# A change to a kernel

A Trainium2 kernel in Tile for eight cores. Each change is traced through the code before it is run; then its result is given, and at the end why.

## The inputs

From the reference program:

~~~python
D_MODEL = 1024
BATCH = 1
SEQ = 256
DEPTH = 2
N_Q_HEADS = 8
N_KV_HEADS = 2
GQA_GROUP = N_Q_HEADS // N_KV_HEADS
HEAD_DIM = 64
WINDOW = 128
WIN_BLOCK = 128
ROPE_THETA = 10000.0
MASK_VALUE = -1e30
HGRN_HEADS = 4
HGRN_KEY_DIM = 128
HGRN_VAL_DIM = 128
HGRN_CHUNK = 16
LOGF_MIN = -4.0
LB_FLOOR = 1e-30
N_GROUPS = 4
EXPERTS_PER_GROUP = 8
N_EXPERTS = N_GROUPS * EXPERTS_PER_GROUP
TOP_K = 2
D_EXPERT = 512
MOE_BLOCK = 128
NORM_EPS = 1e-6
ATTN_Q_W = N_Q_HEADS * HEAD_DIM
ATTN_KV_W = N_KV_HEADS * HEAD_DIM
HGRN_F_W = HGRN_HEADS * HGRN_KEY_DIM
HGRN_V_W = HGRN_HEADS * HGRN_VAL_DIM
SPLIT_SIZES = (ATTN_Q_W, ATTN_KV_W, ATTN_KV_W,
               HGRN_F_W, HGRN_F_W, HGRN_F_W, HGRN_V_W, HGRN_V_W,
               D_MODEL, D_MODEL)
IN_WIDTH = sum(SPLIT_SIZES)
kernel_name = "hybrid_swa_hgrn2_hmoe_encoder"
_drawn_inputs = setup_float32
def setup_float32(seed: int = 0) -> dict:
    key = jax.random.key(0)
    ks = jax.random.split(key, 18)
    f32 = jnp.float32
    nrm = lambda k, shape, scale: jax.random.normal(k, shape, f32) * scale
    return {
        "x": nrm(ks[0], (BATCH, SEQ, D_MODEL), 1.0),
        "attn_norm_g": 1.0 + nrm(ks[1], (DEPTH, D_MODEL), 0.02),
        "w_in": nrm(ks[2], (DEPTH, D_MODEL, IN_WIDTH), D_MODEL ** -0.5),
        "sink_logits": nrm(ks[3], (DEPTH, N_Q_HEADS), 0.5),
        "hgrn_lb_table": nrm(ks[4], (DEPTH, 2, HGRN_F_W), 0.5),
        "hgrn_norm_g": 1.0 + nrm(ks[5], (DEPTH, HGRN_V_W), 0.02),
        "w_up_attn": nrm(ks[6], (DEPTH, ATTN_Q_W, D_MODEL), ATTN_Q_W ** -0.5),
        "w_up_hgrn": nrm(ks[7], (DEPTH, HGRN_V_W, D_MODEL), HGRN_V_W ** -0.5),
        "w_out": nrm(ks[8], (DEPTH, D_MODEL, D_MODEL), D_MODEL ** -0.5),
        "ffn_norm_g": 1.0 + nrm(ks[9], (DEPTH, D_MODEL), 0.02),
        "w_router_group": nrm(ks[10], (DEPTH, D_MODEL, N_GROUPS), D_MODEL ** -0.5),
        "b_router_group": nrm(ks[11], (DEPTH, N_GROUPS), 0.01),
        "w_router_expert": nrm(ks[12], (DEPTH, N_GROUPS, D_MODEL, EXPERTS_PER_GROUP), D_MODEL ** -0.5),
        "b_router_expert": nrm(ks[13], (DEPTH, N_GROUPS, EXPERTS_PER_GROUP), 0.01),
        "w_expert_gate": nrm(ks[14], (DEPTH, N_EXPERTS, D_MODEL, D_EXPERT), D_MODEL ** -0.5),
        "w_expert_up": nrm(ks[15], (DEPTH, N_EXPERTS, D_MODEL, D_EXPERT), D_MODEL ** -0.5),
        "w_expert_down": nrm(ks[16], (DEPTH, N_EXPERTS, D_EXPERT, D_MODEL), D_EXPERT ** -0.5),
        "final_norm_g": 1.0 + nrm(ks[17], (D_MODEL,), 0.02),
    }
def setup_float32(seed=0):
    import zlib
    import numpy as np
    out = dict(_drawn_inputs(seed))
    spreads = {}
    factors = {'sink_logits': 8.0,
     'hgrn_norm_g': 3.063,
     'b_router_expert': 4.183,
     'final_norm_g': 8.206,
     'b_router_group': 2.853}
    for name, (base, spread) in spreads.items():
        noise = np.random.default_rng([zlib.crc32(name.encode()), seed]).standard_normal(out[name].shape)
        drawn = base * np.exp(spread * noise) if base else spread * noise
        out[name] = __import__('jax').numpy.asarray(drawn.astype(out[name].dtype))
    for name, factor in factors.items():
        out[name] = (out[name] * factor).astype(out[name].dtype)
    return out
def setup_inputs():
    return {k: jnp.asarray(v).astype(jnp.bfloat16) for k, v in setup_float32(0).items()}
~~~

## The kernel

This version passes the check below. Parts that the changes do not touch are left out, as marked.

~~~python
import contextlib
import ml_dtypes
import numpy as np
from concourse import bass, mybir
AF = mybir.ActivationFunctionType
OP = mybir.AluOpType
AX = mybir.AxisListType
BF = mybir.dt.bfloat16
F32 = mybir.dt.float32
HF = mybir.dt.float16
U16 = mybir.dt.uint16
ALL = ("core_a", "core_b", "hbm")
GROUPS = [list(range(8))]
DEPTH = 2
CAP = 64
EPS = 1e-6
NEG = -1e30
def input_shard_spec():
    return {
        "sink_logits": (None, ALL),
        "hgrn_lb_table": (None, None, ("core_a", "core_b")),
        "hgrn_norm_g": (None, ALL),
        "w_up_attn": (None, None, ALL),
        "w_up_hgrn": (None, None, ALL),
        "w_out": (None, ALL, None),
        "w_expert_gate": (None, ALL, None, None),
        "w_expert_up": (None, ALL, None, None),
        "w_expert_down": (None, ALL, None, None),
    }
def _consts():
    p = np.arange(128)
    parts = {}
# ... lines 33 to 63 left out
    offs, cols, n = {}, [], 0
# ... lines 65 to 70 left out
def kernel(tc, ins, outs):
    nc = tc.nc
    V, S, PE, GP, SY = nc.vector, nc.scalar, nc.tensor, nc.gpsimd, nc.sync
# ... lines 74 to 76 left out
    with contextlib.ExitStack() as st:
# ... lines 78 to 81 left out
        def T(shape, dt, name):
            return one.tile(list(shape), dt, name=name)
        def L(shape, dt, name):
            return phase[0].tile(list(shape), dt, name=name)
        def PS(dt=F32):
            return psum.tile([128, 512 if dt == F32 else 1024], dt, name="ps")
        chain = []
        def wdma(o, i, depth=4):
            d = SY.dma_start(out=o, in_=i)
            if len(chain) >= depth:
                tc.add_manual_dep(
                    d.ins,
                    chain[-depth].ins.name,
                    mybir.DependencyInfo(mybir.DependencyClass.Sync, mybir.DependencyReason.DATA),
                    reason="short weight queue",
                )
            chain.append(d)
        first = st.enter_context(contextlib.ExitStack())
        phase[0] = first.enter_context(tc.sbuf_pool(name="mx0", bufs=1, reuse_waits="tile"))
        xf = L([128, 2, 1024], HF, "ysend")[:].bitcast(BF)
        for a in range(2):
            SY.dma_start(out=xf[:, a, :], in_=ins["x"][0, 128 * a : 128 * a + 128, :])
        cst = T([128, cn], HF, "cst")
        S.dma_start(out=cst[:], in_=cdram[:, :])
        pid = SY.partition_id()
        def C(name):
            o, n = coff[name]
            return cst[:, o : o + n]
        def CB(name):
            return C(name).bitcast(BF)
        small = T([16, 128], BF, "small")
        V.memset(small[:], 0.0)
        S.dma_start(out=small[0:8, :], in_=ins["attn_norm_g"][0].rearrange("(k p) -> k p", p=128))
        S.dma_start(out=small[8:12, :], in_=ins["hgrn_lb_table"].rearrange("l d p -> (l d) p"))
        S.dma_start(out=small[12:14, 64:128], in_=ins["hgrn_norm_g"][:, :])
        win, wup, wout, wr, we = [], [], [], [], []
        def load_mixer(l):
            w = T([128, 8, 960], BF, "win")
            src = ins["w_in"][l].rearrange("(k p) f -> p k f", p=128)
            off = [
                (256, 128, 1280 + (pid // 2) * 128),
                (384, 128, 1792 + (pid // 2) * 128),
                (128, 128, 768 + (pid // 2) * 128),
                (0, 64, pid * 64),
                (64, 64, 512 + (pid // 4) * 64),
                (512, 64, 640 + (pid // 4) * 64),
                (576, 64, 2304 + pid * 64),
                (640, 64, 2816 + pid * 64),
                (704, 128, 3328 + pid * 128),
                (832, 128, 4352 + pid * 128),
            ]
            for o, n, s in off:
                wdma(w[:, :, o : o + n], src[:, :, bass.ds(s, n)])
            u = T([128, 8, 128], BF, "wup")
            wdma(u[0:64], ins["w_up_attn"][l].rearrange("(r p) f -> p r f", p=64))
            wdma(u[64:128], ins["w_up_hgrn"][l].rearrange("(r p) f -> p r f", p=64))
            o = T([128, 1024], BF, "wout")
            wdma(o[:], ins["w_out"][l])
            win.append(w)
            wup.append(u)
            wout.append(o)
        def load_router(l):
            rg = T([128, 4, 2, 4], BF, "wrg")
            re = T([128, 4, 4, 2, 8], BF, "wre")
            wdma(
                rg[:].rearrange("p g c f -> p g (c f)"),
                ins["w_router_group"][l].rearrange("(g p c) f -> p g (c f)", g=4, c=2),
            )
            wdma(
                re[:].rearrange("p e g c f -> p (e g) (c f)"),
                ins["w_router_expert"][l].rearrange("e (g p c) f -> p (e g) (c f)", g=4, c=2),
            )
            rf = T([128, 4, 2, 36], F32, "wrf")
            gl = gc[:, l].rearrange("p c g -> p g c").unsqueeze(3)
            GP.tensor_tensor(rf[:, :, :, 0:4], rg[:], gl.broadcast_to((128, 4, 2, 4)), OP.mult)
            for e in range(4):
                GP.tensor_tensor(
                    rf[:, :, :, 4 + 8 * e : 12 + 8 * e], re[:, e], gl.broadcast_to((128, 4, 2, 8)), OP.mult
                )
            wr.append(rf)
        def load_experts(l, es):
            for e in es:
                g = wpool.tile([128, 8, 512], BF, name="we")
                u = wpool.tile([128, 8, 512], BF, name="we")
                d = wpool.tile([128, 4, 1024], BF, name="we")
                for t, k in ((g, "w_expert_gate"), (u, "w_expert_up")):
                    s = ins[k][l, e].rearrange("(k p) f -> p k f", p=128)
                    for h in range(2):
                        wdma(t[:, 4 * h : 4 * h + 4, :], s[:, 4 * h : 4 * h + 4, :])
                s = ins["w_expert_down"][l, e].rearrange("(k p) f -> p k f", p=128)
                for h in range(2):
                    wdma(d[:, 2 * h : 2 * h + 2, :], s[:, 2 * h : 2 * h + 2, :])
                we.append((g, u, d))
        load_mixer(0)
        xb = T([128, 256], BF, "xb")
        wdma(xb[:], ins["x"][0][bass.ds(pid * 32, 32), :].rearrange("t (g f) -> g t f", g=4))
        sinkb = T([128, 2], BF, "sinkb")
        wdma(sinkb[:], ins["sink_logits"].rearrange("l o -> o l").broadcast_to((128, 2)))
        rows = T([4, 4, 256], BF, "rows")
        wdma(rows[:, 0, :], ins["attn_norm_g"][1].rearrange("(g f) -> g f", g=4))
        wdma(rows[:, 1:3, :], ins["ffn_norm_g"].rearrange("l (g f) -> g l f", g=4))
        wdma(rows[:, 3, :], ins["final_norm_g"].rearrange("(g f) -> g f", g=4))
        brow = T([32, 2, 36], BF, "brow")
        wdma(brow[:, :, 0:4], ins["b_router_group"][:, :].unsqueeze(0).broadcast_to((32, 2, 4)))
        wdma(brow[:, :, 4:36], ins["b_router_expert"].rearrange("l g e -> l (g e)").unsqueeze(0).broadcast_to((32, 2, 32)))
        mhalf = T([128, 2], F32, "mhalf")
        V.memset(mhalf[:], -0.5)
        def rstd(src, n, cols, name, scale):
            v = L([n, cols], F32, name + "v")
            V.tensor_scalar(v[:], src, scale, EPS, OP.mult, OP.add)
            r = L([n, cols], F32, name + "r")
            GP.tensor_tensor(r[:], v[:], mhalf[0:n, 0:cols], OP.pow)
            return r
        junk = L([128, 8, 260], HF, "mya")[:].rearrange("p a b -> p (a b)")
        junk0, junk1 = junk[:, 0:1024], junk[:, 1024:2048]
        ss0 = L([128, 2], F32, "ss0")
        S.activation(junk0, xf[:, 0, :], AF.Square, accum_out=ss0[:, 0:1])
        V.scalar_tensor_tensor(junk1, xf[:, 1, :], 1.0, xf[:, 1, :], OP.mult, OP.mult, accum_out=ss0[:, 1:2])
        smallT = PS(BF)
        PE.transpose(smallT[:, 0:16], small[0:16, :], CB("identb")[0:16, 0:16])
        sc = T([128, 16], F32, "sc")
        V.tensor_copy(sc[:], smallT[:, 0:16])
        r0 = rstd(ss0[:], 128, 2, "n0", 1.0 / 1024)
        xn0 = L([128, 2, 1024], HF, "yrecv")
        V.tensor_scalar(xn0[:, 0, :], xf[:, 0, :], r0[:, 0:1], None, OP.mult)
        V.tensor_scalar(xn0[:, 1, :], xf[:, 1, :], r0[:, 1:2], None, OP.mult)
        hT0 = L([128, 8, 256], HF, "mhT")
        for k4 in range(2):
            tp = PS(HF)
            for kk_ in range(4):
                k = 4 * k4 + kk_
                for a in range(2):
                    PE.transpose(
                        tp[:, 256 * kk_ + 128 * a : 256 * kk_ + 128 * a + 128],
                        xn0[:, a, 128 * k : 128 * k + 128],
                        C("ident"),
                    )
            for kk_ in range(4):
                k = 4 * k4 + kk_
                if k % 2:
                    S.activation(hT0[:, k, :], tp[:, 256 * kk_ : 256 * kk_ + 256], AF.Copy, scale=sc[:, k : k + 1])
                else:
                    V.tensor_scalar(hT0[:, k, :], tp[:, 256 * kk_ : 256 * kk_ + 256], sc[:, k : k + 1], None, OP.mult)
        identf = T([128, 128], F32, "identf")
        GP.tensor_copy(identf[:], C("ident"))
        samef = T([128, 128], F32, "samef")
        GP.tensor_copy(samef[:], C("same_tok"))
        ones1 = T([128, 1], F32, "ones1")
        GP.memset(ones1[:], 1.0)
        onesb = T([128, 128], HF, "onesb")
        GP.memset(onesb[:], 1.0)
        lbm = T([128, 2], F32, "lbm")
        V.tensor_tensor(lbm[:], sc[:, 8:10], sc[:, 10:12], OP.max)
# ... lines 235 to 247 left out
        fa = T([128, 4], F32, "fa")
        V.tensor_scalar(fa[:], lbv, 1e-30, None, OP.max)
        V.tensor_tensor(fa[:], fa[:], fc[:], OP.add)
        e4 = float(np.exp(-4.0))
        fmin = T([128, 4], F32, "fmin")
        fci = T([128, 4], F32, "fci")
        V.tensor_scalar(fci[:], fc[:], 1e-30, None, OP.max)
        V.reciprocal(fci[:], fci[:])
        V.tensor_scalar(fmin[:], fa[:], -1.0, e4, OP.mult, OP.add)
        V.tensor_tensor(fmin[:], fmin[:], fci[:], OP.mult)
        ka = T([128, 4], F32, "ka")
        V.tensor_scalar(ka[:], fa[:], -0.5, 0.5, OP.mult, OP.add)
        kc = T([128, 4], F32, "kc")
        V.tensor_scalar(kc[:], fc[:], -0.5, None, OP.mult)
        gcol = T([128, 2], F32, "gcol")
        V.tensor_scalar(gcol[:], sc[:, 12:14], 0.5, None, OP.mult)
        kp = [[T([128, 4, 4, 32], BF, "kp%d%d" % (d, a)) for a in range(2)] for d in range(2)]
        for d in range(2):
            for a in range(2):
                GP.memset(kp[d][a][:], 0.0)
        at = [T([128, 2, 128], HF, "at%d" % d) for d in range(2)]
        for d in range(2):
            GP.memset(at[d][:], 0.0)
        xs = T([128, 2, 257], F32, "xs")
        GP.memset(xs[:, :, 0:1], 0.0)
        sinkf = T([128, 2], F32, "sinkf")
        gvec = T([128, 4, 256], BF, "gvec")
        gc = T([128, 2, 2, 4], F32, "gc")
        brf = T([32, 2, 36], F32, "brf")
        xr = T([128, 256], F32, "xr0")
        def late_constants():
            GP.tensor_copy(sinkf[:], sinkb[:])
            GP.tensor_copy(xr[:], xb[:])
            GP.tensor_copy(brf[:], brow[:])
            ps = PS()
            for l in range(2):
                for c in range(2):
                    o = 8 * l + 4 * c
                    PE.matmul(ps[:, o : o + 4], rows[:, 1 + l, c:256:2], CB("identb")[0:4, 0:4], start=True, stop=True)
            V.tensor_copy(gc[:].rearrange("p l c g -> p (l c g)"), ps[:, 0:16])
            for i in range(4):
                ps = PS()
                PE.matmul(ps[:, 0:256], C("grp")[0:4, :], rows[:, i, :], start=True, stop=True)
                S.copy(gvec[:, i, :], ps[:, 0:256])
        def norm_stat(x, name):
            junk = L([128, 256], F32, "junk")
            ss = L([128, 1], F32, name + "ss")
            S.activation(junk[:], x[:], AF.Square, accum_out=ss[:])
            ps = PS()
            PE.matmul(ps[:, 0:1], samef[:], ss[:], start=True, stop=True)
            return rstd(ps[:, 0:1], 128, 1, name, 1.0 / 1024)
        def gather(dst, sends):
            with tc.collective(replica_groups=GROUPS, shared_outs=[dst], sems=1) as cc:
                (sem,) = cc.sems
                inc = 0
                for o, i, kw in sends:
                    inc += cc.remote_dma_broadcast_einops(o, i, remote_sem=sem, **kw)
                cc.wait_inc(sem, inc, acquire=[dst])
        def reduce_tokens(make, x_old, name):
            ys = L([128, 2, 1024], HF, "ysend")
            yr = L([128, 2, 1024], HF, "yrecv")
            for a in range(2):
                for h in range(2):
                    o = ys[:, a, 512 * h : 512 * h + 512]
                    if h == 0:
                        S.copy(o, make(a, h))
                    else:
                        V.tensor_copy(o, make(a, h))
            gather(
                yr[:],
                [(yr[:, a, :], ys[:, a, :], dict(rearrange="R (S p) f -> S (R p) f")) for a in range(2)],
            )
            acc = PS()
# ... lines 321 to 333 left out
        def mixer(l, xr):
            tag = "m"
            w = win[l]
            if l == 0:
                def xk(k):
                    return hT0[:, k, :]
                def xt(k, a, j):
                    return hT0[:, k, 128 * a + 32 * j : 128 * a + 32 * j + 32]
            else:
# ... lines 343 to 350 left out
                hT = L([128, 8, 256], HF, tag + "hT")
                gather(hT[:], [(hT[:], hs[:], dict(repeat="R p f -> S p R f"))])
                hv = hT[:].rearrange("p r (c g q) -> p r c g q", c=2, g=4)
                def xk(k):
                    return hv[:, :, k % 2, k // 2, :]
                def xt(k, a, j):
                    return hv[:, 4 * a + j, k % 2, k // 2, :]
            def proj(dst, c0, n, tp=None):
                for k in range(8):
                    PE.matmul(dst, w[:, k, c0 : c0 + n], xk(k), start=(k == 0), stop=(k == 7), tile_position=tp)
            pz = PS()
            proj(pz[:, 0:256], 256, 128)
            proj(pz[:, 256:512], 384, 128)
            pq = PS()
            proj(pq[:, 0:256], 128, 128)
            pqk = PS()
            proj(pqk[:, 0:256], 0, 128)
            th = L([128, 2, 256], F32, tag + "th")
            S.activation(th[:].rearrange("p a b -> p (a b)"), pz[:, :], AF.Tanh, scale=0.5)
            lf = L([128, 2, 256], F32, tag + "lf")
            kk = L([128, 2, 256], F32, tag + "kk")
            for d in range(2):
                i = 2 * l + d
                V.tensor_scalar(th[:, d, :], th[:, d, :], fmin[:, i : i + 1], None, OP.max)
                GP.tensor_scalar(kk[:, d, :], th[:, d, :], kc[:, i : i + 1], ka[:, i : i + 1], OP.mult, OP.add)
            for d in range(2):
                i = 2 * l + d
                S.activation(lf[:, d, :], th[:, d, :], AF.Ln, scale=fc[:, i : i + 1], bias=fa[:, i : i + 1])
            qc = L([128, 256], HF, tag + "qc")
            qs = L([128, 256], HF, tag + "qs")
# ... lines 381 to 383 left out
            for i, n in enumerate(("q", "k")):
                PE.matmul(pr[0:64, 256 * i : 256 * i + 256], C("sel_" + n), qc[:], start=True, stop=False)
                PE.matmul(pr[0:64, 256 * i : 256 * i + 256], C("rot_" + n), qs[:], start=False, stop=True)
            pvi = PS()
            for a in range(2):
                for k in range(8):
                    for j in range(4):
                        PE.matmul(
# ... lines 392 to 395 left out
                            stop=(k == 7),
                            tile_position=(0, 32 * j),
                        )
            pog = PS()
            proj(pog[64:128, 0:256], 640, 64, (0, 64))
            for d in range(2):
                V.tensor_tensor_scan(
                    xs[:, d, 1:257], ones1[:].broadcast_to((128, 256)), lf[:, d, :], 0.0, OP.mult, OP.add
                )
            tq = L([128, 256], F32, tag + "tq")
            S.activation(tq[:], pq[:, 0:256], AF.Tanh, scale=0.5)
            qh = L([128, 256], F32, tag + "qh")
            dd = L([128, 2, 256], F32, tag + "lf")
            ep = L([128, 2, 256], F32, tag + "ep")
            en = L([128, 2, 256], F32, tag + "en")
            du = L([128, 2, 16], F32, tag + "du")
            eu = L([128, 2, 16], F32, tag + "eu")
            for d in range(2):
                src = xs[:, d, 1:257] if d == 0 else xs[:, d, 0:256]
                mid = xs[:, d, 16:257].rearrange("p (i c) -> p i c", c=1)[:, ::32, :]
                V.tensor_tensor(
                    dd[:, d, :].rearrange("p (i c) -> p i c", c=32),
                    src.rearrange("p (i c) -> p i c", c=32),
                    mid.broadcast_to((128, 8, 32)),
                    OP.subtract,
                )
            GP.tensor_tensor(du[:], xs[:, :, 16:257:16], xs[:, :, 0:256:16], OP.subtract)
            V.scalar_tensor_tensor(qh[:], tq[:], 1.0, pq[:, 0:256], OP.add, OP.mult)
            S.activation(ep[:].rearrange("p a b -> p (a b)"), dd[:].rearrange("p a b -> p (a b)"), AF.Exp)
            S.activation(
                en[:].rearrange("p a b -> p (a b)"), dd[:].rearrange("p a b -> p (a b)"), AF.Exp, scale=-1.0
            )
            S.activation(eu[:], du[:], AF.Exp)
            dx = L([128, 2, 2, 4, 4], F32, tag + "dx")
            dm = L([128, 2, 2, 4], F32, tag + "dm")
            for a in range(2):
                b0 = 128 * a
                mids = xs[:, 0, b0 + 16 : b0 + 128 : 32].unsqueeze(2).broadcast_to((128, 4, 4))
                ends = xs[:, 0, b0 + 32 : b0 + 129 : 32].unsqueeze(1).broadcast_to((128, 4, 4))
                GP.tensor_tensor(dx[:, 0, a], mids, ends, OP.subtract)
                mids = xs[:, 1, b0 + 16 : b0 + 128 : 32].unsqueeze(2).broadcast_to((128, 4, 4))
                beg = xs[:, 1, b0 : b0 + 128 : 32].unsqueeze(1).broadcast_to((128, 4, 4))
# ... lines 438 to 449 left out
            S.activation(
                em[:].rearrange("p d a i -> p (d a i)"), dm[:].rearrange("p d a i -> p (d a i)"), AF.Exp
            )
            qk = L([64, 512], HF, tag + "qk")
            S.copy(qk[:], pr[0:64, :])
            psc = PS()
            for a in range(2):
                PE.matmul(
                    psc[:, 256 * a : 256 * a + 256],
                    qk[:, 128 * a : 128 * a + 128],
                    qk[:, 256:512],
                    start=True,
                    stop=False,
                )
                PE.matmul(
                    psc[:, 128 : 384][:, 128 * a : 128 * a + 128],
                    CB("identb"),
                    CB("bias_win")[:, 128 * a : 128 * a + 128],
                    start=False,
                    stop=True,
                )
            vi = L([128, 2, 128], HF, tag + "vi")
            S.copy(vi[:].rearrange("p a b -> p (a b)"), pvi[:, 0:256])
            def c32(ap):
                return ap.rearrange("p (i c) -> p i c", c=32)
            qm, kx, qx = [], [], []
            for d in range(2):
                eq, ek = (ep, en) if d == 0 else (en, ep)
                q_ = L([128, 256], BF, tag + "qm%d" % d)
                km = L([128, 256], BF, tag + "km%d" % d)
                V.tensor_tensor(km[:], kk[:, d, :], ek[:, d, :], OP.mult)
                V.tensor_tensor(q_[:], qh[:], eq[:, d, :], OP.mult)
                for a in range(2):
                    diag = kp[d][a][:].rearrange("p i j c -> p (i j) c")[:, 0:16:5, :]
                    GP.tensor_copy(diag, c32(km[:, 128 * a : 128 * a + 128]))
                ke = L([128, 256], BF, tag + "ke%d" % d)
                sel = eu[:, d, 1:16:2] if d == 0 else eu[:, d, 0:16:2]
                V.tensor_tensor(c32(ke[:]), c32(km[:]), sel.unsqueeze(2).broadcast_to((128, 8, 32)), OP.mult)
# ... lines 488 to 498 left out
                ks, qsx = (0, 1) if d == 0 else (1, 0)
                kx_ = L([128, 128], BF, tag + "kx%d" % d)
                V.tensor_tensor(
                    c32(kx_[:]),
# ... lines 503 to 505 left out
                )
                qx_ = L([128, 128], BF, tag + "qx%d" % d)
                V.tensor_tensor(
                    c32(qx_[:]),
                    c32(q_[:, 128 * qsx : 128 * qsx + 128]),
                    em[:, d, 1].unsqueeze(2).broadcast_to((128, 4, 32)),
                    OP.mult,
                )
                qm.append(q_)
                kx.append(kx_)
                qx.append(qx_)
            tog = L([128, 256], F32, tag + "tq")
            S.activation(tog[64:128, :], pog[64:128, 0:256], AF.Tanh, scale=0.5)
            sog = L([128, 256], F32, tag + "sog")
            V.scalar_tensor_tensor(sog[64:128, :], tog[64:128, :], 1.0, pog[64:128, 0:256], OP.add, OP.mult)
            ao = L([128, 2, 128], HF, tag + "ao")
            for d in range(2):
                pa = PS()
                for a in range(2):
                    for i in range(4):
                        c0 = 128 * a + 32 * i
                        PE.matmul(
                            pa[:, c0 : c0 + 32],
                            kp[d][a][:, i].rearrange("p j c -> p (j c)"),
                            qm[d][:, c0 : c0 + 32],
                            start=True,
                            stop=True,
                        )
                PE.matmul(pa[:, 256:384], kx[d][:], qx[d][:], start=True, stop=True)
                m = C("le" if d == 0 else "ge").bitcast(U16)
                V.copy_predicated(
                    at[d][:], m.unsqueeze(1).broadcast_to((128, 2, 128)), pa[:, 0:256].rearrange("p (a t) -> p a t", a=2)
                )
                S.copy(ao[:, d, :], pa[:, 256:384])
            po = PS()
            for a in range(2):
                o = po[64:128, 128 * a : 128 * a + 128]
                kw = dict(tile_position=(0, 64))
                PE.matmul(o, vi[:, a, 64:128], at[0][:, a, :], start=True, stop=False, **kw)
                PE.matmul(o, vi[:, a, 64:128], at[1][:, a, :], start=False, stop=False, **kw)
                PE.matmul(o, vi[:, 1 - a, 64:128], ao[:, 1 - a, :], start=False, stop=True, **kw)
            mx = L([128, 2], F32, tag + "mx")
            sc3 = psc[:, :].rearrange("p (a s) -> p a s", a=2)
            V.reduce_max(mx[:], sc3, axis=AX.X)
            nm = L([128, 2], F32, tag + "nm")
            V.tensor_scalar(nm[:], mx[:], sinkf[:, l : l + 1], -1.0, OP.max, OP.mult)
            pf = L([128, 512], HF, tag + "pf")
            den = L([128, 2], F32, tag + "den")
            for a in range(2):
                S.activation(
                    pf[:, 256 * a : 256 * a + 256],
                    sc3[:, a, :],
                    AF.Exp,
                    bias=nm[:, a : a + 1],
                    accum_out=den[:, a : a + 1],
                )
            es = L([128, 2], F32, tag + "es")
            S.activation(es[:], nm[:], AF.Exp, bias=sinkf[:, l : l + 1])
            V.tensor_tensor(den[:], den[:], es[:], OP.add)
            V.reciprocal(den[:], den[:])
            pn = L([128, 512], HF, tag + "pn")
            for a in range(2):
                V.tensor_scalar(
                    pn[:, 256 * a : 256 * a + 256], pf[:, 256 * a : 256 * a + 256], den[:, a : a + 1], None, OP.mult
                )
            ptp = PS(HF)
            for a in range(2):
                for b in range(2):
                    PE.transpose(
                        ptp[:, 256 * b + 128 * a : 256 * b + 128 * a + 128],
                        pn[:, 256 * a + 128 * b : 256 * a + 128 * b + 128],
                        C("ident"),
                    )
            pt = L([128, 512], HF, tag + "pt")
            V.tensor_copy(pt[:], ptp[:, 0:512])
            pya = PS()
            for b in range(2):
                PE.matmul(
                    pya[0:64, 0:256], vi[:, b, 0:64], pt[:, 256 * b : 256 * b + 256], start=(b == 0), stop=(b == 1)
                )
            yp = L([128, 260], HF, tag + "yp")
            S.copy(yp[0:64, 0:256], pya[0:64, 0:256])
            o2 = L([128, 256], BF, tag + "o2")
            S.activation(o2[64:128, :], po[64:128, 0:256], AF.Square)
            V.scalar_tensor_tensor(
                yp[64:128, 0:256], po[64:128, 0:256], gcol[64:128, l : l + 1], sog[64:128, :], OP.mult, OP.mult
            )
            pss = PS()
            for a in range(2):
                PE.matmul(
                    pss[:, a : a + 1], o2[64:128, 128 * a : 128 * a + 128], onesb[64:128, 0:1], start=True, stop=True
                )
            sq = yp[:, 256:260].bitcast(BF)
            V.tensor_copy(sq[:, 0:2], pss[:, 0:2])
            V.tensor_tensor(sq[:, 2:4], pss[:, 0:2], sq[:, 0:2], OP.subtract)
            ya = L([128, 8, 260], HF, tag + "ya")
            gather(ya[:], [(ya[:], yp[:], dict(repeat="R p f -> S p R f"))])
            pg = PS()
            proj(pg[:, 0:256], 704, 128)
            proj(pg[:, 256:512], 832, 128)
            tg = L([128, 2, 256], F32, tag + "th")[:].rearrange("p a b -> p (a b)")
            S.activation(tg, pg[:, :], AF.Tanh, scale=0.5)
            sg = L([128, 2, 256], F32, tag + "kk")[:].rearrange("p a b -> p (a b)")
            V.tensor_scalar(sg, tg, 0.5, 0.5, OP.mult, OP.add)
            ssr = L([128, 2], F32, tag + "ssr")
            V.reduce_sum(ssr[:], ya[:, :, 256:260].bitcast(BF).rearrange("p r (h a) -> p a r h", h=2), axis=AX.XY)
            rs = rstd(ssr[:], 128, 2, tag + "h", 1.0 / 512)
            pua, puh = PS(), PS()
            for r_ in range(8):
                PE.matmul(pua[:, 0:256], wup[l][0:64, r_, :], ya[0:64, r_, 0:256], start=(r_ == 0), stop=(r_ == 7))
                PE.matmul(
                    puh[:, 0:256],
                    wup[l][64:128, r_, :],
                    ya[64:128, r_, 0:256],
                    start=(r_ == 0),
# ... lines 621 to 623 left out
            for a in range(2):
                PE.matmul(
                    prs[:, 128 * a : 128 * a + 128],
                    rs[:, a : a + 1].broadcast_to((128, 128)),
                    identf[:],
                    start=True,
                    stop=True,
                )
            gh = L([128, 256], F32, tag + "sog")
            m1 = L([128, 256], F32, tag + "m1")
            m2 = L([128, 256], F32, tag + "m2")
            mg = L([128, 256], HF, tag + "mg")
            V.tensor_tensor(m1[:], pua[:, 0:256], sg[:, 0:256], OP.mult)
            V.tensor_tensor(gh[:], prs[:, 0:256], sg[:, 256:512], OP.mult)
            V.tensor_tensor(m2[:], puh[:, 0:256], gh[:], OP.mult)
# ... lines 639 to 643 left out
            )
            def make(a, h):
                ps = PS()
                PE.matmul(
                    ps[:, :], mg[:, 128 * a : 128 * a + 128], wout[l][:, 512 * h : 512 * h + 512], start=True, stop=True
                )
                return ps[:, :]
            return reduce_tokens(make, xr, "xr1")
        def moe(l, xr):
            tag = "e"
            tp = PS()
# ... lines 655 to 761 left out
            for e2_ in range(2):
# ... lines 763 to 785 left out
                for h in range(2):
                    py = PS()
                    for f in range(4):
                        for i in range(2):
                            d = we[4 * l + 2 * e2_ + i][2]
                            PE.matmul(
# ... lines 792 to 795 left out
                                stop=(f == 3),
                                tile_position=(0, 64 * i),
                            )
                    if h == 0:
                        S.copy(yy[:, 512 * h : 512 * h + 512], py[:, :])
                    else:
                        V.tensor_copy(yy[:, 512 * h : 512 * h + 512], py[:, :])
            def make(a, h):
                ps = PS()
                for b in range(2):
                    PE.matmul(
                        ps[:, :],
                        wtT[:, b, a, :],
                        ysb[b][:, 512 * h : 512 * h + 512],
                        start=(b == 0),
                        stop=(b == 1),
                    )
                return ps[:, :]
            return reduce_tokens(make, xr, "xr0")
        for l in range(DEPTH):
            if l == 0:
                load_experts(0, [0])
                late_constants()
                load_router(0)
                load_experts(0, [1, 2, 3])
                xr = mixer(l, xr)
                load_mixer(1)
                load_router(1)
                load_experts(1, range(4))
# ... lines 825 to 830 left out
        with tc.sbuf_pool(name="fin", bufs=1, reuse_waits="tile") as phase[0]:
            r = norm_stat(xr, "fin")
            fb = L([128, 256], BF, "fb")
            V.scalar_tensor_tensor(fb[:], xr[:], r[:], gvec[:, 3, :], OP.mult, OP.mult)
            fall = L([128, 8, 256], BF, "fall")
            gather(fall[:], [(fall[:], fb[:], dict(repeat="R p f -> S p R f"))])
            ov = out[0].rearrange("(r q) (g f) -> g q r f", q=32, g=4)
            for g in range(4):
                (SY if g % 2 == 0 else S).dma_start(out=ov[g], in_=fall[32 * g : 32 * g + 32, :, :])
~~~

## The check

Each version is built for the chip and then run in the instruction-level simulator with its race detector on. The run must end, and the outputs must be finite and agree with the reference within bounds. A version can fail by a data race, a semaphore race, a deadlock, NaN or inf, wrong values, a read of memory that it has not written, or a refusal by the build. The simulator fills memory that was never written with NaN and refuses most reads of bytes that still belong to an earlier tile. Tile gives a tile its slot at its first write; tiles of one tag take their slots in the order in which the code first writes them, while other ready work may be reordered; a deadlock over slots is found when the kernel is built.

## Change 1, to the kernel above

~~~diff
--- before.py
+++ after.py
@@ -114,7 +114,7 @@
         S.dma_start(out=small[0:8, :], in_=ins["attn_norm_g"][0].rearrange("(k p) -> k p", p=128))
         S.dma_start(out=small[8:12, :], in_=ins["hgrn_lb_table"].rearrange("l d p -> (l d) p"))
         S.dma_start(out=small[12:14, 64:128], in_=ins["hgrn_norm_g"][:, :])
-        win, wup, wout, wr, we = [], [], [], [], []
+        win, wup, wout, wr, we, rw = [], [], [], [], [], []
         def load_mixer(l):
             w = T([128, 8, 960], BF, "win")
             src = ins["w_in"][l].rearrange("(k p) f -> p k f", p=128)
@@ -151,6 +151,9 @@
                 re[:].rearrange("p e g c f -> p (e g) (c f)"),
                 ins["w_router_expert"][l].rearrange("e (g p c) f -> p (e g) (c f)", g=4, c=2),
             )
+            rw.append((rg, re))
+        def prep_router(l):
+            rg, re = rw[l]
             rf = T([128, 4, 2, 36], F32, "wrf")
             gl = gc[:, l].rearrange("p c g -> p g c").unsqueeze(3)
             GP.tensor_tensor(rf[:, :, :, 0:4], rg[:], gl.broadcast_to((128, 4, 2, 4)), OP.mult)
@@ -164,13 +167,11 @@
                 g = wpool.tile([128, 8, 512], BF, name="we")
                 u = wpool.tile([128, 8, 512], BF, name="we")
                 d = wpool.tile([128, 4, 1024], BF, name="we")
-                for t, k in ((g, "w_expert_gate"), (u, "w_expert_up")):
+                for t, k in ((g, "w_expert_gate"), (u, "w_expert_up"), (d, "w_expert_down")):
                     s = ins[k][l, e].rearrange("(k p) f -> p k f", p=128)
-                    for h in range(2):
-                        wdma(t[:, 4 * h : 4 * h + 4, :], s[:, 4 * h : 4 * h + 4, :])
-                s = ins["w_expert_down"][l, e].rearrange("(k p) f -> p k f", p=128)
-                for h in range(2):
-                    wdma(d[:, 2 * h : 2 * h + 2, :], s[:, 2 * h : 2 * h + 2, :])
+                    n = t.shape[1] // 4
+                    for h in range(4):
+                        wdma(t[:, n * h : n * h + n, :], s[:, n * h : n * h + n, :])
                 we.append((g, u, d))
         load_mixer(0)
         xb = T([128, 256], BF, "xb")
@@ -186,11 +187,9 @@
         wdma(brow[:, :, 4:36], ins["b_router_expert"].rearrange("l g e -> l (g e)").unsqueeze(0).broadcast_to((32, 2, 32)))
         mhalf = T([128, 2], F32, "mhalf")
         V.memset(mhalf[:], -0.5)
-        def rstd(src, n, cols, name, scale):
-            v = L([n, cols], F32, name + "v")
-            V.tensor_scalar(v[:], src, scale, EPS, OP.mult, OP.add)
+        def rstd(src, n, cols, name, count):
             r = L([n, cols], F32, name + "r")
-            GP.tensor_tensor(r[:], v[:], mhalf[0:n, 0:cols], OP.pow)
+            GP.scalar_tensor_tensor(r[:], src, count * EPS, mhalf[0:n, 0:cols], OP.add, OP.pow)
             return r
         junk = L([128, 8, 260], HF, "mya")[:].rearrange("p a b -> p (a b)")
         junk0, junk1 = junk[:, 0:1024], junk[:, 1024:2048]
@@ -201,10 +200,10 @@
         PE.transpose(smallT[:, 0:16], small[0:16, :], CB("identb")[0:16, 0:16])
         sc = T([128, 16], F32, "sc")
         V.tensor_copy(sc[:], smallT[:, 0:16])
-        r0 = rstd(ss0[:], 128, 2, "n0", 1.0 / 1024)
+        r0 = rstd(ss0[:], 128, 2, "n0", 1024)
         xn0 = L([128, 2, 1024], HF, "yrecv")
-        V.tensor_scalar(xn0[:, 0, :], xf[:, 0, :], r0[:, 0:1], None, OP.mult)
-        V.tensor_scalar(xn0[:, 1, :], xf[:, 1, :], r0[:, 1:2], None, OP.mult)
+        V.tensor_scalar(xn0[:, 0, :], xf[:, 0, :], r0[:, 0:1], 32.0, OP.mult, OP.mult)
+        V.tensor_scalar(xn0[:, 1, :], xf[:, 1, :], r0[:, 1:2], 32.0, OP.mult, OP.mult)
         hT0 = L([128, 8, 256], HF, "mhT")
         for k4 in range(2):
             tp = PS(HF)
@@ -271,12 +270,12 @@
         xs = T([128, 2, 257], F32, "xs")
         GP.memset(xs[:, :, 0:1], 0.0)
         sinkf = T([128, 2], F32, "sinkf")
+        GP.tensor_copy(sinkf[:], sinkb[:])
         gvec = T([128, 4, 256], BF, "gvec")
         gc = T([128, 2, 2, 4], F32, "gc")
         brf = T([32, 2, 36], F32, "brf")
         xr = T([128, 256], F32, "xr0")
         def late_constants():
-            GP.tensor_copy(sinkf[:], sinkb[:])
             GP.tensor_copy(xr[:], xb[:])
             GP.tensor_copy(brf[:], brow[:])
             ps = PS()
@@ -284,18 +283,18 @@
                 for c in range(2):
                     o = 8 * l + 4 * c
                     PE.matmul(ps[:, o : o + 4], rows[:, 1 + l, c:256:2], CB("identb")[0:4, 0:4], start=True, stop=True)
-            V.tensor_copy(gc[:].rearrange("p l c g -> p (l c g)"), ps[:, 0:16])
+            V.tensor_scalar(gc[:].rearrange("p l c g -> p (l c g)"), ps[:, 0:16], 32.0, None, OP.mult)
             for i in range(4):
                 ps = PS()
                 PE.matmul(ps[:, 0:256], C("grp")[0:4, :], rows[:, i, :], start=True, stop=True)
-                S.copy(gvec[:, i, :], ps[:, 0:256])
+                S.activation(gvec[:, i, :], ps[:, 0:256], AF.Copy, scale=32.0)
         def norm_stat(x, name):
             junk = L([128, 256], F32, "junk")
             ss = L([128, 1], F32, name + "ss")
             S.activation(junk[:], x[:], AF.Square, accum_out=ss[:])
             ps = PS()
             PE.matmul(ps[:, 0:1], samef[:], ss[:], start=True, stop=True)
-            return rstd(ps[:, 0:1], 128, 1, name, 1.0 / 1024)
+            return rstd(ps[:, 0:1], 128, 1, name, 1024)
         def gather(dst, sends):
             with tc.collective(replica_groups=GROUPS, shared_outs=[dst], sems=1) as cc:
                 (sem,) = cc.sems
@@ -368,7 +367,7 @@
             th = L([128, 2, 256], F32, tag + "th")
             S.activation(th[:].rearrange("p a b -> p (a b)"), pz[:, :], AF.Tanh, scale=0.5)
             lf = L([128, 2, 256], F32, tag + "lf")
-            kk = L([128, 2, 256], F32, tag + "kk")
+            kk = L([128, 2, 256], HF, tag + "kk")
             for d in range(2):
                 i = 2 * l + d
                 V.tensor_scalar(th[:, d, :], th[:, d, :], fmin[:, i : i + 1], None, OP.max)
@@ -404,10 +403,10 @@
                 )
             tq = L([128, 256], F32, tag + "tq")
             S.activation(tq[:], pq[:, 0:256], AF.Tanh, scale=0.5)
-            qh = L([128, 256], F32, tag + "qh")
+            qh = L([128, 256], HF, tag + "qh")
             dd = L([128, 2, 256], F32, tag + "lf")
-            ep = L([128, 2, 256], F32, tag + "ep")
-            en = L([128, 2, 256], F32, tag + "en")
+            ep = L([128, 2, 256], BF, tag + "ep")
+            en = L([128, 2, 256], BF, tag + "en")
             du = L([128, 2, 16], F32, tag + "du")
             eu = L([128, 2, 16], F32, tag + "eu")
             for d in range(2):
@@ -470,6 +469,23 @@
                 )
             vi = L([128, 2, 128], HF, tag + "vi")
             S.copy(vi[:].rearrange("p a b -> p (a b)"), pvi[:, 0:256])
+            mx = L([128, 2], F32, tag + "mx")
+            sc3 = psc[:, :].rearrange("p (a s) -> p a s", a=2)
+            V.reduce_max(mx[:], sc3, axis=AX.X)
+            nm = L([128, 2], F32, tag + "nm")
+            V.tensor_scalar(nm[:], mx[:], sinkf[:, l : l + 1], -1.0, OP.max, OP.mult)
+            pf = L([128, 512], HF, tag + "pf")
+            den = L([128, 2], F32, tag + "den")
+            for a in range(2):
+                S.activation(
+                    pf[:, 256 * a : 256 * a + 256],
+                    sc3[:, a, :],
+                    AF.Exp,
+                    bias=nm[:, a : a + 1],
+                    accum_out=den[:, a : a + 1],
+                )
+            es = L([128, 2], F32, tag + "es")
+            S.activation(es[:], nm[:], AF.Exp, bias=sinkf[:, l : l + 1])
             def c32(ap):
                 return ap.rearrange("p (i c) -> p i c", c=32)
             qm, kx, qx = [], [], []
@@ -514,6 +530,13 @@
                 qm.append(q_)
                 kx.append(kx_)
                 qx.append(qx_)
+            V.tensor_tensor(den[:], den[:], es[:], OP.add)
+            V.reciprocal(den[:], den[:])
+            pn = L([128, 512], HF, tag + "pn")
+            for a in range(2):
+                V.tensor_scalar(
+                    pn[:, 256 * a : 256 * a + 256], pf[:, 256 * a : 256 * a + 256], den[:, a : a + 1], None, OP.mult
+                )
             tog = L([128, 256], F32, tag + "tq")
             S.activation(tog[64:128, :], pog[64:128, 0:256], AF.Tanh, scale=0.5)
             sog = L([128, 256], F32, tag + "sog")
@@ -537,37 +560,6 @@
                     at[d][:], m.unsqueeze(1).broadcast_to((128, 2, 128)), pa[:, 0:256].rearrange("p (a t) -> p a t", a=2)
                 )
                 S.copy(ao[:, d, :], pa[:, 256:384])
-            po = PS()
-            for a in range(2):
-                o = po[64:128, 128 * a : 128 * a + 128]
-                kw = dict(tile_position=(0, 64))
-                PE.matmul(o, vi[:, a, 64:128], at[0][:, a, :], start=True, stop=False, **kw)
-                PE.matmul(o, vi[:, a, 64:128], at[1][:, a, :], start=False, stop=False, **kw)
-                PE.matmul(o, vi[:, 1 - a, 64:128], ao[:, 1 - a, :], start=False, stop=True, **kw)
-            mx = L([128, 2], F32, tag + "mx")
-            sc3 = psc[:, :].rearrange("p (a s) -> p a s", a=2)
-            V.reduce_max(mx[:], sc3, axis=AX.X)
-            nm = L([128, 2], F32, tag + "nm")
-            V.tensor_scalar(nm[:], mx[:], sinkf[:, l : l + 1], -1.0, OP.max, OP.mult)
-            pf = L([128, 512], HF, tag + "pf")
-            den = L([128, 2], F32, tag + "den")
-            for a in range(2):
-                S.activation(
-                    pf[:, 256 * a : 256 * a + 256],
-                    sc3[:, a, :],
-                    AF.Exp,
-                    bias=nm[:, a : a + 1],
-                    accum_out=den[:, a : a + 1],
-                )
-            es = L([128, 2], F32, tag + "es")
-            S.activation(es[:], nm[:], AF.Exp, bias=sinkf[:, l : l + 1])
-            V.tensor_tensor(den[:], den[:], es[:], OP.add)
-            V.reciprocal(den[:], den[:])
-            pn = L([128, 512], HF, tag + "pn")
-            for a in range(2):
-                V.tensor_scalar(
-                    pn[:, 256 * a : 256 * a + 256], pf[:, 256 * a : 256 * a + 256], den[:, a : a + 1], None, OP.mult
-                )
             ptp = PS(HF)
             for a in range(2):
                 for b in range(2):
@@ -583,6 +575,13 @@
                 PE.matmul(
                     pya[0:64, 0:256], vi[:, b, 0:64], pt[:, 256 * b : 256 * b + 256], start=(b == 0), stop=(b == 1)
                 )
+            po = PS()
+            for a in range(2):
+                o = po[64:128, 128 * a : 128 * a + 128]
+                kw = dict(tile_position=(0, 64))
+                PE.matmul(o, vi[:, a, 64:128], at[0][:, a, :], start=True, stop=False, **kw)
+                PE.matmul(o, vi[:, a, 64:128], at[1][:, a, :], start=False, stop=False, **kw)
+                PE.matmul(o, vi[:, 1 - a, 64:128], ao[:, 1 - a, :], start=False, stop=True, **kw)
             yp = L([128, 260], HF, tag + "yp")
             S.copy(yp[0:64, 0:256], pya[0:64, 0:256])
             o2 = L([128, 256], BF, tag + "o2")
@@ -600,16 +599,21 @@
             V.tensor_tensor(sq[:, 2:4], pss[:, 0:2], sq[:, 0:2], OP.subtract)
             ya = L([128, 8, 260], HF, tag + "ya")
             gather(ya[:], [(ya[:], yp[:], dict(repeat="R p f -> S p R f"))])
+            if l == 0:
+                late_constants()
+            prep_router(l)
             pg = PS()
             proj(pg[:, 0:256], 704, 128)
             proj(pg[:, 256:512], 832, 128)
             tg = L([128, 2, 256], F32, tag + "th")[:].rearrange("p a b -> p (a b)")
             S.activation(tg, pg[:, :], AF.Tanh, scale=0.5)
-            sg = L([128, 2, 256], F32, tag + "kk")[:].rearrange("p a b -> p (a b)")
-            V.tensor_scalar(sg, tg, 0.5, 0.5, OP.mult, OP.add)
+            sg = L([128, 2, 256], F32, tag + "sg")[:].rearrange("p a b -> p (a b)")
+            V.tensor_scalar(sg[:, 0:256], tg[:, 0:256], 0.5, 0.5, OP.mult, OP.add)
+            root = float(0.5 * np.sqrt(512.0))
+            V.tensor_scalar(sg[:, 256:512], tg[:, 256:512], root, root, OP.mult, OP.add)
             ssr = L([128, 2], F32, tag + "ssr")
             V.reduce_sum(ssr[:], ya[:, :, 256:260].bitcast(BF).rearrange("p r (h a) -> p a r h", h=2), axis=AX.XY)
-            rs = rstd(ssr[:], 128, 2, tag + "h", 1.0 / 512)
+            rs = rstd(ssr[:], 128, 2, tag + "h", 512)
             pua, puh = PS(), PS()
             for r_ in range(8):
                 PE.matmul(pua[:, 0:256], wup[l][0:64, r_, :], ya[0:64, r_, 0:256], start=(r_ == 0), stop=(r_ == 7))
@@ -815,7 +819,6 @@
         for l in range(DEPTH):
             if l == 0:
                 load_experts(0, [0])
-                late_constants()
                 load_router(0)
                 load_experts(0, [1, 2, 3])
                 xr = mixer(l, xr)
~~~

### Trace

1. The hunks, in the diff's order.
 - `rw` list added. `load_router` now ends at the two DMAs and `rw.append((rg, re))`; the new `prep_router(l)` does the `GP.tensor_tensor` products into `wrf`.
 - `load_experts`: each of g, u, d goes in four pieces of `n = t.shape[1] // 4`.
 - `rstd`: tile `name + "v"` and its `V.tensor_scalar` go; one `GP.scalar_tensor_tensor` reads `src` itself. The argument becomes a count.
 - `r0` takes 1024; the two `xn0` lines gain a factor 32.0.
 - `sinkf` copy moves out of `late_constants`.
 - `gc` and `gvec` scaled by 32.
 - `norm_stat` passes 1024.
 - `kk`, `qh` become HF; `ep`, `en` become BF.
 - Softmax statistics (`mx` to `es`) move up to after `vi`; `den`, `pn` to after the `qx` loop; `po` to after `pya`.
 - After the `ya` gather: `late_constants()` at l == 0, and `prep_router(l)`. `sg` gets its own tag and a factor sqrt(512) on its second half; `rs` uses 512.
 - The old `late_constants()` call is dropped.

2. Router split. Is `rw[l]` filled before `prep_router(l)`? For l = 0, `load_router(0)` precedes `mixer(0, xr)`; for l = 1, `load_router(1)` stands after `mixer(0)` and before the second trip. The list holds entry 0 at the first call and entry 1 at the second. `gc` is written in `late_constants()`, which precedes `prep_router(0)` in the code. `wr.append(rf)` follows in order 0, 1, before each `moe`. The second `wrg`/`wre` write comes in code after the first pair's GP reads, so a shared slot would be freed by reads already issued. Closed by that order.

3. Expert pieces. g and u have shape[1] = 8, so n = 2: slices 0:2, 2:4, 4:6, 6:8. d has shape[1] = 4, so n = 1: 0:1 up to 3:4. The source view `(k p) f -> p k f` gives 1024/128 = 8 and 512/128 = 4. All bytes are covered; the chain's dependency points backwards by four to an earlier DMA. Closed.

4. `rstd` algebra. Old: (s/N + EPS)^-0.5. New: (s + N·EPS)^-0.5, which is the old value divided by sqrt(N). For N = 1024 the missing factor is 32, for 512 it is sqrt(512). `xn0` multiplies by 32; `gvec` and `gc` carry 32; the second half of `sg` uses root = 0.5·sqrt(512) on tanh plus root, which is sigmoid times sqrt(512), and `gh` multiplies exactly `sg[:, 256:512]` by `prs`. The final line multiplies `r` by `gvec[:, 3, :]`. The printed scales agree; uses of `gc` and `gvec` in the omitted lines cannot be seen. No mismatch on the page.

5. `rstd` operands, call by call. The new line is `GP.scalar_tensor_tensor(r[:], src, count * EPS, mhalf[0:n, 0:cols], OP.add, OP.pow)`. Where does `src` live?
 - `rstd(ss0[:], ...)`: `ss0 = L([128, 2], ...)`, SBUF.
 - `rstd(ssr[:], ...)`: `ssr = L(...)`, SBUF.
 - `norm_stat`: `ps = PS()`, then `PE.matmul(ps[:, 0:1], samef[:], ss[:], ...)`, then `return rstd(ps[:, 0:1], 128, 1, name, 1024)`. `PS` is `psum.tile(...)`; a matmul can write only PSUM, so this `src` is a PSUM operand.
 In the old code `V.tensor_scalar(v[:], src, ...)` on the Vector engine read that PSUM column and wrote SBUF, and the GpSimd power read only `v` and `mhalf`. That evacuation is now gone, and a GpSimd instruction reads PSUM itself. The Trainium skill, on the PSUM page, says that GpSimd has no PSUM read or write port and that any GpSimd operation with a PSUM operand fails the back end's verifier. Is the path reached? `r = norm_stat(xr, "fin")` is printed and unconditional in the `fin` pool, so it is. The engine is fixed as `nc.gpsimd`, not `nc.any`, so nothing reroutes it. This is a fault on every schedule, found while building.

6. `sinkf` moved. `wdma(sinkb[:], ...)` is traced before the copy; Tile orders the GP read after that DMA. Its readers `nm` and `es` come in the mixer. Closed.

7. `late_constants` inside the mixer. `xr` is the tile passed as `mixer`'s parameter, and the closure writes the same outer tile at l = 0, since the outer rebinding happens only when `mixer` returns. Is it read earlier in `mixer(0)`? The printed l == 0 branch uses `hT0`; `xr` is used at `reduce_tokens(make, xr, "xr1")`, after the call. `brf`, `gvec` are for later. Five `PS()` tiles are each evacuated before the function ends in the code. Closed for the printed lines.

8. Moved softmax. `psc` is written by the score and bias matmuls above; `sc3`, `nm`, `pf`, `den`, `es` follow them. `pn` reads `pf` and `den` after the reciprocal, and `ptp` comes later. `psc` is now freed earlier. `po` needs `at` and `ao`, made in the `pa` loop above; it is read by `o2` and `yp` afterwards. Its accumulation per column block starts and ends within three matmuls. Closed.

9. Dtypes and space. `kk` falls from 2048 to 1024 bytes per partition, `ep` and `en` likewise, `qh` from 1024 to 512; the new `sg` adds 2048. The total falls. As for values, `ep` and `en` in BF feed products already stored in BF (`km`, `qm`), so one more rounding of the same size is added; `kk` in HF lies between 0 and 1. Exponent range is kept by BF. No overflow is visible.

10. Weighing. The printed scales, orders and slots hold, with small precision losses. What decides is step 5: a GpSimd instruction with a PSUM input in `norm_stat`, certain on every schedule and met before any simulation. The forecast is that the build refuses the kernel.

Verdict before the run: the build refuses it (chance of passing: 3 in 100).

### Result

The version was refused by the build.

~~~text
ValueError: I-156: Engine Pool is invalid for TensorScalarPtr instruction. Must be DVE. A scalar_tensor_tensor runs only on the Vector engine (DVE), and the compiler refuses the program. Use nc.vector.scalar_tensor_tensor
~~~

## Why change 1 failed

Another version passed the same check. Against the failing version:

~~~diff
--- before.py
+++ after.py
@@ -187,9 +187,11 @@
         wdma(brow[:, :, 4:36], ins["b_router_expert"].rearrange("l g e -> l (g e)").unsqueeze(0).broadcast_to((32, 2, 32)))
         mhalf = T([128, 2], F32, "mhalf")
         V.memset(mhalf[:], -0.5)
-        def rstd(src, n, cols, name, count):
+        def rstd(src, n, cols, name, scale):
+            v = L([n, cols], F32, name + "v")
+            V.tensor_scalar(v[:], src, scale, EPS, OP.mult, OP.add)
             r = L([n, cols], F32, name + "r")
-            GP.scalar_tensor_tensor(r[:], src, count * EPS, mhalf[0:n, 0:cols], OP.add, OP.pow)
+            GP.tensor_tensor(r[:], v[:], mhalf[0:n, 0:cols], OP.pow)
             return r
         junk = L([128, 8, 260], HF, "mya")[:].rearrange("p a b -> p (a b)")
         junk0, junk1 = junk[:, 0:1024], junk[:, 1024:2048]
@@ -200,10 +202,10 @@
         PE.transpose(smallT[:, 0:16], small[0:16, :], CB("identb")[0:16, 0:16])
         sc = T([128, 16], F32, "sc")
         V.tensor_copy(sc[:], smallT[:, 0:16])
-        r0 = rstd(ss0[:], 128, 2, "n0", 1024)
+        r0 = rstd(ss0[:], 128, 2, "n0", 1.0 / 1024)
         xn0 = L([128, 2, 1024], HF, "yrecv")
-        V.tensor_scalar(xn0[:, 0, :], xf[:, 0, :], r0[:, 0:1], 32.0, OP.mult, OP.mult)
-        V.tensor_scalar(xn0[:, 1, :], xf[:, 1, :], r0[:, 1:2], 32.0, OP.mult, OP.mult)
+        V.tensor_scalar(xn0[:, 0, :], xf[:, 0, :], r0[:, 0:1], None, OP.mult)
+        V.tensor_scalar(xn0[:, 1, :], xf[:, 1, :], r0[:, 1:2], None, OP.mult)
         hT0 = L([128, 8, 256], HF, "mhT")
         for k4 in range(2):
             tp = PS(HF)
@@ -283,18 +285,18 @@
                 for c in range(2):
                     o = 8 * l + 4 * c
                     PE.matmul(ps[:, o : o + 4], rows[:, 1 + l, c:256:2], CB("identb")[0:4, 0:4], start=True, stop=True)
-            V.tensor_scalar(gc[:].rearrange("p l c g -> p (l c g)"), ps[:, 0:16], 32.0, None, OP.mult)
+            V.tensor_copy(gc[:].rearrange("p l c g -> p (l c g)"), ps[:, 0:16])
             for i in range(4):
                 ps = PS()
                 PE.matmul(ps[:, 0:256], C("grp")[0:4, :], rows[:, i, :], start=True, stop=True)
-                S.activation(gvec[:, i, :], ps[:, 0:256], AF.Copy, scale=32.0)
+                S.copy(gvec[:, i, :], ps[:, 0:256])
         def norm_stat(x, name):
             junk = L([128, 256], F32, "junk")
             ss = L([128, 1], F32, name + "ss")
             S.activation(junk[:], x[:], AF.Square, accum_out=ss[:])
             ps = PS()
             PE.matmul(ps[:, 0:1], samef[:], ss[:], start=True, stop=True)
-            return rstd(ps[:, 0:1], 128, 1, name, 1024)
+            return rstd(ps[:, 0:1], 128, 1, name, 1.0 / 1024)
         def gather(dst, sends):
             with tc.collective(replica_groups=GROUPS, shared_outs=[dst], sems=1) as cc:
                 (sem,) = cc.sems
@@ -608,12 +610,10 @@
             tg = L([128, 2, 256], F32, tag + "th")[:].rearrange("p a b -> p (a b)")
             S.activation(tg, pg[:, :], AF.Tanh, scale=0.5)
             sg = L([128, 2, 256], F32, tag + "sg")[:].rearrange("p a b -> p (a b)")
-            V.tensor_scalar(sg[:, 0:256], tg[:, 0:256], 0.5, 0.5, OP.mult, OP.add)
-            root = float(0.5 * np.sqrt(512.0))
-            V.tensor_scalar(sg[:, 256:512], tg[:, 256:512], root, root, OP.mult, OP.add)
+            V.tensor_scalar(sg, tg, 0.5, 0.5, OP.mult, OP.add)
             ssr = L([128, 2], F32, tag + "ssr")
             V.reduce_sum(ssr[:], ya[:, :, 256:260].bitcast(BF).rearrange("p r (h a) -> p a r h", h=2), axis=AX.XY)
-            rs = rstd(ssr[:], 128, 2, tag + "h", 512)
+            rs = rstd(ssr[:], 128, 2, tag + "h", 1.0 / 512)
             pua, puh = PS(), PS()
             for r_ in range(8):
                 PE.matmul(pua[:, 0:256], wup[l][0:64, r_, :], ya[0:64, r_, 0:256], start=(r_ == 0), stop=(r_ == 7))
~~~

The fault is the new line in `rstd`, `GP.scalar_tensor_tensor(r[:], src, count * EPS, mhalf[0:n, 0:cols], OP.add, OP.pow)`. `GP` is `nc.gpsimd`, the Pool engine. The message calls the instruction TensorScalarPtr and says that its engine must be DVE: a `scalar_tensor_tensor` runs only on the Vector engine. That rule comes from the message and looks at the opcode and the engine, not at where `src` lies. So every call of `rstd` offends, the first one traced being `r0 = rstd(ss0[:], 128, 2, "n0", 1024)`, whose operands are all SBUF.

The repair restores `V.tensor_scalar(v[:], src, scale, EPS, OP.mult, OP.add)` and `GP.tensor_tensor(r[:], v[:], mhalf[0:n, 0:cols], OP.pow)`, so no `scalar_tensor_tensor` is left on Pool. That cures the refusal. The other hunks shown take back the factors 32.0 and `root` that the count form needed.

The same line held a second breach: `norm_stat` passes `ps[:, 0:1]`, a PSUM column, to a Pool instruction, which the Trainium skill's PSUM page forbids. The repair removes it too, because the Vector engine reads the column again. The message does not mention it.

On a chip. The build refuses this version, so no program exists and nothing reaches a chip.

The trace in hindsight. The refusal was reached by a different cause: step 5 found the right line but blamed its PSUM operand, while the message blames the opcode on Pool. Step 5 passed `ss0` and `ssr` as SBUF and never asked whether Pool may run `scalar_tensor_tensor`; those two calls are refused as well. Step 10 repeats the error where it says that the PSUM input in `norm_stat` decides. The PSUM breach is a real second fault by the skill page, absent from the passing version; its refusal was not run.

No step's numbers are false. Steps 4 and 7 rested partly on left-out lines, and said so. The passing version keeps the four-piece expert loads, the moved softmax, `prep_router`, the moved `sinkf` copy, the moved `late_constants()` call, and the changed dtypes, which settles steps 2, 3, 6, 7, 8 and 9 for the simulator. The factor algebra of step 4 was taken back, so it stays not run.

To carry over. When a change fuses two instructions into one, check first that the fused opcode exists on the engine named, then each operand's memory for that engine: here `scalar_tensor_tensor` is Vector-only, and Pool cannot read PSUM.
